# A change to a kernel

A Trainium2 kernel in raw Bass. Each change is traced through the code before it is run; then its result is given, and at the end why.

## The inputs

From the reference program:

~~~python
D_MODEL = 1024
BATCH = 1
SEQ = 1024
DEPTH = 1
DEC_BATCH = 8
DEC_SEQ = 8
PAST_LEN = 4096
PAGE_SIZE = 128
N_META = 16
MLA_HEADS = 8
MLA_Q_RANK = 256
MLA_KV_RANK = 128
MLA_NOPE = 64
MLA_ROPE = 32
MLA_V = 64
MLA_WIDTH = MLA_HEADS * MLA_V
MLA_SCALE = (MLA_NOPE + MLA_ROPE) ** -0.5
ROPE_THETA = 10000.0
Q_BLOCK = 128
HG_HEADS = 4
HG_DK = 128
HG_DV = 128
HG_WIDTH = HG_HEADS * HG_DV
HG_CHUNK = 64
N_EXPERTS = 64
TOP_K = 8
D_EXPERT = 256
D_SHARED = 256
ROUTED_SCALE = 2.5
MOE_BLOCK = 128
NORM_EPS = 1e-6
ALPHA = (2.0 * DEPTH) ** 0.25
BETA = (8.0 * DEPTH) ** -0.25
IN_SPLITS = (MLA_Q_RANK, MLA_KV_RANK, MLA_ROPE, HG_HEADS * HG_DK, HG_HEADS * HG_DK,
             HG_WIDTH, HG_WIDTH, D_MODEL, D_MODEL)
D_IN = MLA_Q_RANK + MLA_KV_RANK + MLA_ROPE + 2 * HG_HEADS * HG_DK + 2 * HG_WIDTH + 2 * D_MODEL
kernel_name = 'hybrid_mla_hgrn2_moe_step'
~~~

The reference program's inputs, by name, type and shape:

~~~text
x_prompt: float32 [1, 1024, 1024]
x_sample: float32 [8, 8, 1024]
cache_mla_ckv: float32 [1, 320, 128, 128]
cache_mla_krope: float32 [1, 320, 128, 32]
state_hgrn: float32 [1, 8, 4, 128, 128]
page_table: int32 [8, 32]
meta_tokens: float32 [16, 1024]
hg_lb_logits: float32 [2, 512]
w_in: float32 [1, 1024, 4512]
q_norm: float32 [1, 256]
kv_norm: float32 [1, 128]
w_uq: float32 [1, 256, 768]
w_uk: float32 [1, 128, 8, 64]
w_uv: float32 [1, 128, 8, 64]
hg_norm: float32 [1, 128]
w_br_mla: float32 [1, 512, 1024]
w_br_hg: float32 [1, 512, 1024]
w_out: float32 [1, 1024, 1024]
ln1_g: float32 [1, 1024]
ln1_b: float32 [1, 1024]
router_w: float32 [1, 1024, 64]
router_bias: float32 [1, 64]
w_exp_gate: float32 [1, 64, 1024, 256]
w_exp_up: float32 [1, 64, 1024, 256]
w_exp_down: float32 [1, 64, 256, 1024]
w_sh_gate: float32 [1, 1024, 256]
w_sh_up: float32 [1, 1024, 256]
w_sh_down: float32 [1, 256, 1024]
ln2_g: float32 [1, 1024]
ln2_b: float32 [1, 1024]
~~~

## The kernel

This version passes the check below. Parts that the changes do not touch are left out, as marked.

~~~python
import concourse.bass as bass
from concourse import mybir
# ... lines 3 to 8 stand in the diff
ACT = mybir.ActivationFunctionType
AX = mybir.AxisListType
DM, SEQ, N_META, SAMPLES, NEW, PAST, PAGE = 1024, 1024, 16, 8, 8, 4096, 128
HEADS, NOPE, ROPE, VDIM, QRANK, CKV = 8, 64, 32, 64, 256, 128
HGH, HGD = 4, 128
EXPERTS, TOPK, DEXP = 64, 8, 256
# ... lines 15 to 21 left out
T = TP + TS
NT = -(-T // 128)
LAST = T - 128 * (NT - 1)
# ... lines 25 to 27 left out
KD = DM // 128
# ... lines 29 to 34 left out
C_GB = C_GA + DM
D_IN = C_GB + DM
CAP = 192
HALF = CAP // 2
VCAP = -(-T // CAP) * CAP
KOVER = VCAP // CAP - 1
SLOTS = EXPERTS * VCAP + CAP
NBLK_MAX = EXPERTS + (T * TOPK) // CAP + 2
def rows(i):
    return 128 if i < NT - 1 else LAST
class Arena:
    def __init__(self, tensor, words):
        self.tensor, self.words, self.at = tensor, words, 0
    def take(self, *shape):
        n = int(np.prod(shape))
        v = self.tensor[:, self.at:self.at + n]
        self.at += n
        assert self.at <= self.words, (self.at, self.words)
        if len(shape) == 2:
# ... lines 54 to 59 stand in the diff
        self.eng, self.sem, self.n = eng, sem, 0
    def did(self, ins):
        ins.then_inc(self.sem, 1)
        self.n += 1
        return self.n
    def settle(self):
        self.eng.wait_ge(self.sem, self.n)
    def link(self, ins):
        self.did(ins)
        self.settle()
# ... lines 70 to 75 stand in the diff
    sq = arena.take(3, T)
    cosT, sinT = arena.take(T), arena.take(T)
    rstd = arena.take(T)
    cqT = arena.take(2, T)
    ra, rb = arena.take(T), arena.take(T)
# ... lines 81 to 86 left out
    sem = S.sem
# ... lines 88 to 108 left out
    def evacuated(eng, g):
        eng.wait_ge(group_free[g % 2], g // 2 + 1)
# ... lines 111 to 116 left out
    def _(sp):
        sp.dma_start(S.ident, I["c_ident"]).then_inc(consts, 16)
        for i in range(NT):
# ... lines 120 to 125 left out
            elif i < NT - 1:
# ... lines 127 to 130 left out
        for g, c in enumerate((C_Q, C_Q + 128, C_KV)):
# ... lines 132 to 138 left out
        for dst, dsts, src in ((O[2], O[5], S.ckv_rows), (O[3], O[6], krrow)):
            sp.dma_start(v(dst)[0:full].rearrange("(i p) c -> p i c", p=128), src[:, 0:NT - 1]).then_inc(kv_out, 16)
            sp.dma_start(v(dst)[full:TP], src[0:TAIL, NT - 1]).then_inc(kv_out, 16)
            sp.dma_start(w(dsts), src[TAIL:LAST, NT - 1]).then_inc(kv_out, 16)
        sp.wait_ge(kv_out, 6 * 16)
    @block.gpsimd
    def _(pool):
# ... lines 146 to 150 left out
        for dst, src in ((cosT, I["c_cos"]), (sinT, I["c_sin"]),
# ... lines 152 to 154 left out
            pool.dma_start(dst, src, allow_slow_non_contiguous=True).then_inc(w_small, 16)
# ... lines 156 to 162 left out
        pool.memset(S.ones, 1.0).then_inc(ones_ready, 1)
    @block.tensor
    def _(pe):
# ... lines 166 to 219 left out
        for q, (dst, w, first, n, p) in enumerate(row_banks):
# ... lines 221 to 224 left out
            src = S.ckvT if w == CKV else S.krT[0:ROPE]
# ... lines 226 to 229 left out
    def copy_xT(eng, i, g, copy):
        eng.wait_ge(x_turned, 2 * i + g + 1)
        src = PS[:, (2 * i + g) % 8].rearrange("p (k t) -> p k t", k=4)[:, :, 0:rows(i)]
        copy(S.xT[:, 4 * g:4 * g + 4, 128 * i:128 * i + rows(i)], src).then_inc(xT_ready[g], 1)
    @block.scalar
    def _(act):
        for i in range(NT):
            copy_xT(act, i, 0, act.copy)
        for g, (kind, a) in enumerate(groups):
# ... lines 239 to 250 left out
            elif kind == "qn":
                if a >= 2:
                    act.wait_ge(group_full, groups.index(("lat", 2 * (a - 2) + 1)) + 1)
                act.copy(col3(qn[:, a % 2]), bank3(g)).then_inc(group_free[g % 2], 1)
# ... lines 255 to 294 left out
        for q, (dst, w, first, n, p) in enumerate(row_banks):
# ... lines 296 to 299 left out
    arena.at = mark
def stage_prompt_attention(nc, S, I, O):
    arena, PS, sem = S.arena, S.psum, S.sem
    mark = arena.at
    QT = NT - 1
# ... lines 305 to 313 left out
    setup, wuv_in, krz_zero, krz_ready, bf_ready = sem("a_setup"), sem("a_wuv"), sem("a_krz0"), sem("a_krz"), sem("a_bf")
# ... lines 315 to 320 left out
    HI = QT - 4
# ... lines 322 to 341 left out
    def _(pe):
        pe.wait_ge(krz_ready, 4)
        pe.wait_ge(bf_ready, 2)
        pe.wait_ge(wuv_in, 16)
        with pe.Fori(0, HEADS // 2) as it:
# ... lines 347 to 365 left out
            def turn(w):
# ... lines 367 to 411 left out
    def copy_back(eng, g, copy):
        for i in range(g, QT, 2):
            eng.wait_ge(t_full, i + 1)
            copy(S.mlaT[:, :, 128 * i:128 * (i + 1)], PS[:, i].rearrange("p (k t) -> p k t", k=4)).then_inc(t_copied[g], 1)
    @block.scalar
    def _(act):
        act.wait_ge(krz_zero, 1)
        for j in range(4):
            act.copy(krz[ROPE * j:ROPE * (j + 1), j], S.krT[0:ROPE]).then_inc(krz_ready, 1)
        with act.Fori(0, HEADS // 2) as it:
            for step in range(W + 2):
                if step < W:
# ... lines 424 to 433 left out
                    src = PS[:, 2 * (w % 2):2 * (w % 2) + 2].rearrange("p b c -> p (b c)")[:, 0:keys]
                    act.activation(probs[:, w % 2, 0:keys], src, ACT.Exp, bias=nmax[:, w % 4:w % 4 + 1],
                                   accum_out=sums[:, w % 4:w % 4 + 1]).then_inc(p_ready, 1)
                if step >= 2:
                    w = step - 2
                    act.wait_ge(o_full, W * it + w + 1)
                    act.copy(oT, PS[:, 6, 0:128]).then_inc(o_copied, 1)
                if 1 <= step < W + 1:
# ... lines 442 to 444 left out
                    act.copy(probsT[:, 0:n].rearrange("p a b -> p (a b)"), PS[:, 4, 0:128 * n]).then_inc(lo_copied, 1)
        copy_back(act, 0, act.copy)
    @block.vector
    def _(dve):
        dve.memset(krz.rearrange("p a b -> p (a b)"), 0.0).then_inc(krz_zero, 1)
        dve.wait_ge(setup, 16)
        dve.tensor_copy(causal_b, causal).then_inc(bf_ready, 1)
        dve.tensor_copy(S.ident_b, S.ident).then_inc(bf_ready, 1)
        with dve.Fori(0, HEADS // 2) as it:
            for step in range(W + 3):
                if step < W:
# ... lines 456 to 458 left out
                    src = PS[:, 2 * (w % 2):2 * (w % 2) + 2].rearrange("p b c -> p (b c)")[:, 0:keys]
                    dve.tensor_reduce(nmax[:, w % 4:w % 4 + 1], src, AX.X, ALU.max, negate=True).then_inc(max_ready, 1)
# ... lines 461 to 475 left out
        first = 128 * QT
# ... lines 477 to 481 left out
        for h in range(HEADS):
            j = ROPE * (h % 4)
            src = S.qrope[j:j + ROPE, h // 4]
# ... lines 485 to 489 left out
    arena.at = mark
def stage_sample_attention(nc, S, I, O):
    arena, PS, sem = S.arena, S.psum, S.sem
# ... lines 493 to 511 left out
    consts, pages_in, bf_ready = sem("s_consts"), sem("s_pages"), sem("s_bf")
# ... lines 513 to 533 left out
    def _(pool):
        ckv = I["cache_mla_ckv"][0].rearrange("n (k r) c -> (n k) (r c)", r=16)
        kro = I["cache_mla_krope"][0].rearrange("n (k r) c -> (n k) (r c)", r=16)
        def load_pair(n):
            s = n % 2
            for hf in range(2):
                for e in range(2):
# ... lines 541 to 543 left out
                    pool.indirect_dma_start(out=past_c[:, s, at:at + 4].rearrange("p a c -> p (a c)"), out_offset=None,
                                            in_=ckv, in_offset=rows_of).then_inc(past_in[s][hf], 16)
                    pool.indirect_dma_start(out=past_r[:, s, at:at + 4].rearrange("p a c -> p (a c)"), out_offset=None,
                                            in_=kro, in_offset=rows_of).then_inc(past_in[s][hf], 16)
# ... lines 548 to 557 left out
    def _(pe):
        pe.wait_ge(bf_ready, 2)
# ... lines 560 to 568 left out
        def turn(s, g, done, n, before):
# ... lines 570 to 651 left out
    def _(act):
        def copy_scores(s, g, done, n):
            act.wait_ge(sc_full, done)
            act.copy(sc[:, s, 512 * g:512 * g + n], PS[:, 4 + g % 2, 0:n]).then_inc(sc_copied, 1)
# ... lines 656 to 659 left out
        def copy_turned(buf, g, done, n):
# ... lines 661 to 663 left out
            act.copy(buf[0:k, 0:w], PS[0:k, 6 + g % 2, 0:w]).then_inc(pt_copied, 1)
        act.wait_ge(bf_ready, 2)
# ... lines 666 to 671 left out
        with act.Fori(0, 2) as it:
            for s in range(2):
                for g in range(NG):
                    if g < GROUPS:
                        for e in range(2):
# ... lines 677 to 679 left out
                            act.copy(kT[:, g % 2, e], PS[:, e]).then_inc(ck_copied, 1)
# ... lines 681 to 697 left out
    def _(dve):
# ... lines 699 to 701 left out
        dve.tensor_copy(smask_b.rearrange("p a b -> p (a b)"), smask).then_inc(bf_ready, 1)
        dve.tensor_copy(tmask_b, tmask).then_inc(bf_ready, 1)
# ... lines 704 to 716 left out
        def scale(s, g, n):
            dve.tensor_scalar(sc[:, s, 512 * g:512 * g + n], sc[:, s, 512 * g:512 * g + n], rinv[:, s:s + 1], None,
                              ALU.mult).then_inc(scaled, 1)
# ... lines 720 to 752 left out
    arena.at = mark
def stage_recurrence_inputs(nc, S, I, O):
    arena, PS, sem = S.arena, S.psum, S.sem
# ... lines 756 to 762 left out
    row_full, row_free, sig_ready = sem("h_rf"), [sem("h_re0"), sem("h_re1")], sem("h_sig")
# ... lines 764 to 802 left out
    def _(act):
# ... lines 804 to 807 left out
        for g in range(2 * HGH):
            act.wait_ge(group_full, g + 1)
            if g % 2:
                act.activation(col3(S.hf[:, g // 2]), bank3(g), ACT.Sigmoid).then_inc(group_free[1], 1)
            else:
                act.copy(col3(S.hq[:, g // 2]), bank3(g)).then_inc(group_free[0], 1)
        for i in range(NT):
            r = rows(i)
            act.wait_ge(row_full, 2 * i + 1)
            act.copy(S.hrows[0:r, i, 0:512], PS[0:r, 2 * (i % 2)]).then_inc(row_free[0], 1)
# ... lines 818 to 820 left out
            act.activation(sig[0:r, i % 2], PS[0:r, 2 * (i % 2) + 1], ACT.Sigmoid).then_inc(sig_ready, 1)
    @block.vector
    def _(dve):
# ... lines 824 to 837 left out
        for i in range(NT):
            r = rows(i)
            dve.wait_ge(sig_ready, i + 1)
# ... lines 841 to 843 left out
    arena.at = mark
def stage_recurrence(nc, S, I, O):
    arena, PS, sem = S.arena, S.psum, S.sem
    mark = arena.at
    LV = 7
    FULL = NT - 1
# ... lines 850 to 896 left out
    def _(pe):
        def level(b, done, wait, n=128):
# ... lines 899 to 948 left out
        base = 8 * (FULL // 2)
        for l in range(5):
            if l:
                pe.wait_ge(lv_used[0], base + l)
            level(0, None, (grown[0], base + l) if l else (in_ready[0], FULL // 2 + 1), n)
        pe.wait_ge(grown[0], base + 5)
        turn_k(0, FULL, n)
        pe.wait_ge(lv_used[0], base + 5)
# ... lines 957 to 975 left out
    def _(act):
        def bring(b, of, n=128):
            act.copy(h3(Q[:, b], n), of(S.hq))
            act.copy(h3(TL[0][:, b], n), of(S.hf))
            act.activation(h3(K[:, b], n), of(S.hf), ACT.Copy, bias=1.0, scale=-1.0).then_inc(in_ready[b], 1)
# ... lines 981 to 987 left out
        with act.Fori(0, FULL // 2) as it:
            for b in range(2):
                bring(b, lambda v: v[:, :, bass.ds(128 * (2 * it + b), 128)])
            for b in range(2):
                act.wait_ge(kr_full, 2 * it + b + 1)
                act.copy(KR[:, b], PS[:, 4]).then_inc(kr_copied, 1)
            for b in range(2):
                out_norm(b, 2 * it + b + 1)
            for b in range(2):
                act.wait_ge(t_full, 2 * it + b + 1)
                act.copy(carrier[:, 16 + b:17 + b], S.ident[:, 0:1])
                act.copy(S.hq[:, :, bass.ds(128 * (2 * it + b), 128)], h3(PS[:, 6])).then_inc(t_copied, 1)
# ... lines 1000 to 1002 left out
        act.copy(KR[0:n, 0], PS[0:n, 4]).then_inc(kr_copied, 1)
        out_norm(0, FULL + 1, n)
        act.wait_ge(t_full, FULL + 1)
        act.copy(S.hq[:, :, 128 * FULL:T], h3(PS[:, 6], n)).then_inc(t_copied, 1)
    @block.vector
    def _(dve):
# ... lines 1009 to 1044 left out
        def new_state(st, bank, tot, u, last=True):
# ... lines 1046 to 1072 left out
        n, base = LAST, 8 * (FULL // 2)
        for l in range(4):
            take_level(0, l, base + l + 1, n)
            if l:
                dve.wait_ge(grown[0], base + l)
            grow(0, l, n)
        take_level(0, 4, base + 5, n, only=TAIL)
        dve.wait_ge(grown[0], base + 4)
# ... lines 1081 to 1096 left out
    arena.at = mark
def stage_merge(nc, S, I, O):
    arena, PS, sem = S.arena, S.psum, S.sem
# ... lines 1100 to 1105 left out
    unit_full, sig_ready, gated, merged_ready, table_set = sem("m_full"), sem("m_sig"), sem("m_gated"), sem("m_ready"), sem("m_table")
# ... lines 1107 to 1109 left out
    def _(sp):
        def load(s, cols):
            for at, rows_, c in ((0, I["w_in"][0], C_GA), (KD + BR, I["w_in"][0], C_GB)):
                sp.dma_start(w[:, s, at:at + KD], rows_[:, cols(c)].rearrange("(k p) n -> p k n", p=128)).then_inc(w_in[s], 16)
# ... lines 1114 to 1137 left out
    def _(act):
        with act.Fori(0, KD // 2) as it:
            for u in range(U):
# ... lines 1141 to 1143 left out
                act.activation(sb[:, u % 2], PS[:, 4 * (u % 2) + 2, 0:CH], ACT.Sigmoid).then_inc(sig_ready, 1)
    @block.vector
    def _(dve):
        for j in range(2):
            dve.memset(unused[:, j:j + 1], 0.0).then_inc(merged_ready, 1)
        with dve.Fori(0, KD // 2) as it:
            for u in range(U):
                s, n = u // NCH, u % NCH
                dve.wait_ge(sig_ready, U * it + u + 1)
                dve.tensor_tensor(sa[:, u % 2], sa[:, u % 2], PS[:, 4 * (u % 2) + 1, 0:CH], ALU.mult)
                dve.tensor_tensor(sb[:, u % 2], sb[:, u % 2], PS[:, 4 * (u % 2) + 3, 0:CH], ALU.mult).then_inc(gated, 1)
                dve.wait_ge(gated, U * it + u + 1)
# ... lines 1156 to 1158 left out
    arena.at = mark
def stage_route(nc, S, I, O):
    arena, PS, sem = S.arena, S.psum, S.sem
# ... lines 1162 to 1165 left out
    wr = arena.take(KD, EXPERTS)
# ... lines 1167 to 1177 left out
    before, before_b = arena.take(128), arena.take(64).bitcast(BF16)
    ones_b = arena.take(64).bitcast(BF16)
# ... lines 1180 to 1182 left out
    w_in, c_in, bf_ready = sem("o_w"), sem("o_c"), sem("o_bf")
# ... lines 1184 to 1191 left out
    def _(sp):
        sp.dma_start(wout, I["w_out"][0].rearrange("(k p) n -> p k n", p=128)).then_inc(w_in, 16)
        sp.dma_start(wr, I["router_w"][0].rearrange("(k p) n -> p k n", p=128)).then_inc(w_in, 16)
# ... lines 1195 to 1213 left out
        sp.dma_start(S.x1_dram[T + 128:T + CAP], S.x1[0:CAP - 128, 1]).then_inc(x1_out, 16)
        sp.wait_ge(x1_out, 16 * (NT + 2))
    @block.gpsimd
    def _(pool):
        for i in range(NT):
            pool.wait_ge(entry_ready, i + 1)
            for k in range(TOPK):
                pool.indirect_dma_start(out=S.table, out_offset=bass.IndirectOffsetOnAxis(ap=slot_i[0:rows(i), i % 2, k:k + 1], axis=0),
                                        in_=entry[0:rows(i), i % 2, k].bitcast(I32), in_offset=None).then_inc(scattered[i % 2], 16)
# ... lines 1223 to 1225 left out
    def _(pe):
# ... lines 1227 to 1235 left out
        def turn(i):
            r = rows(i)
            pe.wait_ge(x1_ready, i + 1)
            for g in range(2):
                if i:
                    pe.wait_ge(t_copied[g], i)
                for k in range(4):
                    ins = pe.transpose(PS[:, 4 + g, 128 * k:128 * k + r], S.x1[0:r, i, 512 * g + 128 * k:512 * g + 128 * (k + 1)], S.ident[0:r, 0:r])
                ins.then_inc(t_full, 1)
        def route(i):
# ... lines 1246 to 1250 left out
            for k in range(KD):
                ins = pe.matmul(PS[0:r, 6, 0:EXPERTS], S.xT[:, k, 128 * i:128 * i + r], wr[:, k], start=(k == 0), stop=(k == KD - 1))
            ins.then_inc(logit_full, 1)
        def places(i):
# ... lines 1255 to 1258 left out
            for j in range(i):
                pe.matmul(PS[0:r, 7, 0:EXPERTS], ones_b[:, 0:r], sel_b[:, j], start=(j == 0), stop=False)
            pe.matmul(PS[0:r, 7, 0:EXPERTS], before_b[0:r, 0:r], sel_b[0:r, i], start=(i == 0), stop=True).then_inc(place_full, 1)
        pe.wait_ge(w_in, 32)
        pe.wait_ge(bf_ready, 2)
        for i in range(NT + 2):
            if i < NT:
                mix(i)
            if 1 <= i <= NT:
                turn(i - 1)
# ... lines 1269 to 1272 left out
        for j in range(NT):
# ... lines 1274 to 1276 left out
            ins = pe.matmul(PS[:, 6, 0:EXPERTS], ones_b[0:r], sel_b[0:r, j], start=(j == 0), stop=(j == NT - 1))
        ins.then_inc(count_full, 1)
        pe.wait_ge(cols_ready, 1)
        for c in range(2):
            ins = pe.transpose(PS[0:1, 0, 128 * c:128 * (c + 1)], cols[:, c:c + 1], S.ident)
        ins.then_inc(tab_full, 1)
    def copy_back(eng, g, i, copy):
        eng.wait_ge(t_full, 2 * i + g + 1)
        copy(S.xT[:, 4 * g:4 * g + 4, 128 * i:128 * i + rows(i)],
             PS[:, 4 + g].rearrange("p (k t) -> p k t", k=4)[:, :, 0:rows(i)]).then_inc(t_copied[g], 1)
    @block.scalar
    def _(act):
        for i in range(NT + 1):
# ... lines 1290 to 1293 left out
            if i:
                r = rows(i - 1)
                copy_back(act, 0, i - 1, act.copy)
                act.wait_ge(logit_full, i)
                if i > 2:
                    act.wait_ge(entry_ready, i - 2)
                act.activation(score[0:r, (i - 1) % 2], PS[0:r, 6, 0:EXPERTS], ACT.Sigmoid).then_inc(score_ready, 1)
    @block.vector
    def _(dve):
# ... lines 1303 to 1309 stand in the diff
            y = S.x1[0:r, i]
            dve.wait_ge(mix_full, i + 1)
            dve.wait_ge(x_in[s], {0: 32, 8: 112}.get(i, 16 * (i // 2 + 1 + (1 - s))))
            dve.scalar_tensor_tensor(y, x[0:r, s], ALPHA, PS[0:r, 2 * s:2 * s + 2].rearrange("p b c -> p (b c)"),
# ... lines 1314 to 1321 left out
            own.link(dve.tensor_scalar(y, y, mv[0:r, s, 0:1], mv[0:r, s, 2:3], ALU.subtract, ALU.mult))
# ... lines 1323 to 1339 left out
        def enter(i):
            r, s = rows(i), i % 2
            dve.wait_ge(place_full, i + 1)
            own.link(dve.tensor_tensor(place[0:r, s], PS[0:r, 7, 0:EXPERTS], eoff[0:r], ALU.add))
# ... lines 1344 to 1349 left out
            own.did(dve.tensor_copy(entry[0:r, s, :, 0].bitcast(I32), token[0:r, i:i + 1].to_broadcast([r, TOPK])))
# ... lines 1351 to 1362 left out
        own.link(dve.tensor_scalar(over[:, 0], PS[:, 6, 0:EXPERTS], float(CAP), None, ALU.is_gt))
        for k in range(1, KOVER):
            own.link(dve.scalar_tensor_tensor(over[:, k], PS[:, 6, 0:EXPERTS], float(CAP * (k + 1)), over[:, k - 1], ALU.is_gt, ALU.add))
# ... lines 1366 to 1369 left out
        own.did(dve.tensor_scalar(cols[:, 0:1], cols[:, 2:3], float(EXPERTS - 1), None, ALU.min))
        own.link(dve.tensor_tensor(cols[:, 4:5], pid, cols[:, 3:4], ALU.subtract))
        own.link(dve.tensor_scalar(cols[:, 5:6], cols[:, 4:5], float(CAP), float(CAP), ALU.mult, ALU.add))
        own.link(dve.scalar_tensor_tensor(cols[:, 6:7], cols[:, 2:3], float(VCAP), cols[:, 5:6], ALU.mult, ALU.add))
        dve.tensor_scalar(cols[:, 1:2], cols[:, 6:7], float(EXPERTS * VCAP), None, ALU.min).then_inc(cols_ready, 1)
# ... lines 1375 to 1381 left out
    arena.at = mark
def stage_shared(nc, S, I, O):
    arena, PS, sem = S.arena, S.psum, S.sem
    mark = arena.at
    w = arena.take(2, KD, DEXP)
    wd = arena.take(2, DM)
    hT = arena.take(2, T)
    sg = arena.take(T)
    y = arena.take(3, DM)
    w_in, wd_in, full, gate_free = sem("d_w"), sem("d_wd"), sem("d_full"), sem("d_free")
    sig_ready, h_own, h_ready, row_full, y_ready, y_out = (sem("d_" + n) for n in ("sg", "ho", "hr", "rf", "yr", "yo"))
    y_out = [y_out, sem("d_yo1"), sem("d_yo2")]
# ... lines 1394 to 1399 left out
    def _(sp):
        for j, name in enumerate(("w_sh_gate", "w_sh_up")):
            sp.dma_start(w[:, j], I[name][0].rearrange("(k p) n -> p k n", p=128)).then_inc(w_in, 16)
        sp.dma_start(wd, I["w_sh_down"][0].rearrange("(k p) n -> p k n", p=128)).then_inc(wd_in, 16)
        for i in range(NT):
            sp.wait_ge(y_ready, i + 1)
            src = y[0:rows(i), i % 3]
            sp.dma_start(S.y_dram[128 * i:128 * i + rows(i)], src).then_inc(y_out[i % 3], 16)
            if i < 2:
                n = 128 if i == 0 else CAP - 128
                sp.dma_start(S.y_dram[T + 128 * i:T + 128 * i + n], y[0:n, i]).then_inc(y_out[i], 16)
        for j, n in enumerate((4, 4, 3)):
            sp.wait_ge(y_out[j], 16 * n)
    @block.tensor
    def _(pe):
        pe.wait_ge(w_in, 32)
        for g in range(4):
# ... lines 1417 to 1419 left out
            if g == 3:
                pe.wait_ge(h_ready, 1)
            for n in range(NCH):
                for k in range(KD):
                    ins = pe.matmul(bank3(g)[:, n], w[:, j, k, 128 * f:128 * (f + 1)], S.xT[:, k, CH * n:CH * (n + 1)],
                                    start=(k == 0), stop=(k == KD - 1))
            ins.then_inc(full, 1)
        pe.wait_ge(wd_in, 16)
        pe.wait_ge(h_ready, 2)
        for i in range(NT):
# ... lines 1430 to 1432 left out
            for c in range(2):
                for f in range(2):
                    ins = pe.matmul(PS[0:r, 2 * (i % 4) + c], hT[:, f, 128 * i:128 * i + r], wd[:, f, 512 * c:512 * (c + 1)],
# ... lines 1436 to 1438 left out
    def _(act):
        for f in range(2):
            act.wait_ge(full, 2 * f + 1)
            if f:
                act.wait_ge(h_ready, 1)
            act.activation(col3(sg), bank3(0), ACT.Sigmoid).then_inc(sig_ready, 1)
    @block.vector
    def _(dve):
        for f in range(2):
            dve.wait_ge(sig_ready, f + 1)
            dve.tensor_tensor(col3(sg), col3(sg), bank3(0), ALU.mult).then_inc(gate_free, 1)
            dve.wait_ge(gate_free, f + 1)
            dve.wait_ge(full, 2 * f + 2)
            dve.tensor_tensor(col3(hT[:, f]), col3(sg), bank3(1), ALU.mult).then_inc(h_ready, 1)
        for i in range(NT):
            r = rows(i)
            dve.wait_ge(row_full, i + 1)
            if i >= 3:
                dve.wait_ge(y_out[i % 3], 16 * (i // 3 + (1 if i % 3 < 2 else 0)))
            dve.scalar_tensor_tensor(y[0:r, i % 3], S.x1[0:r, i], ALPHA, PS[0:r, 2 * (i % 4):2 * (i % 4) + 2].rearrange("p b c -> p (b c)"),
                                     ALU.mult, ALU.add).then_inc(y_ready, 1)
# ... lines 1460 to 1485 stand in the diff
        last = last_pair(sp)
        def first_slot(n):
            return sp.value_load(S.blocks_i[0:1, 1, bass.ds(n, 1)], min_val=0, max_val=SLOTS - CAP)
        def expert(n):
            return sp.value_load(S.blocks_i[0:1, 0, bass.ds(n, 1)], min_val=0, max_val=EXPERTS - 1)
# ... lines 1491 to 1524 stand in the diff
        def gather(s, turn):
            pool.wait_ge(gi_in[s], 16 * (turn + 1))
            pool.sem_inc(passed, 1)
            for hf in range(2):
                pool.indirect_dma_start(out=xg[0:HALF, s, hf], out_offset=None, in_=S.x1_dram,
# ... lines 1530 to 1538 stand in the diff
            for hf in range(2):
                pool.indirect_dma_start(out=S.y_dram, in_=y[0:HALF, s, hf], in_offset=None, compute_op=ALU.add,
                                        out_offset=bass.IndirectOffsetOnAxis(ap=si[0:HALF, s, 2 * hf:2 * hf + 1].bitcast(I32), axis=0)
                                        ).then_inc(y_out[s], 16)
        def body(it, ends):
            for s in range(2):
                if not ends:
                    pool.wait_ge(xr_full, 4 * (2 * it + s + 1))
                    gather(s, it + 1)
                scatter(s, it)
            pool.wait_ge(y_out[1], 32 * (it + 1))
        gather(0, 0)
        gather(1, 0)
        with pool.Fori(0, last) as it:
            body(it, False)
        body(last, True)
# ... lines 1555 to 1593 stand in the diff
                gate_up(s, it)
                more = not (ends and s)
                nxt = (1, it) if s == 0 else (0, it + 1)
                for p in range(4):
                    if more:
                        turn(*nxt, p)
# ... lines 1600 to 1660 stand in the diff
    S.close(block)
    arena.at = mark
def stage_out(nc, S, I, O):
    arena, PS, sem = S.arena, S.psum, S.sem
    mark = arena.at
    y = arena.take(NT, DM)
    gb = arena.take(2, DM)
# ... lines 1668 to 1672 left out
    def _(sp):
# ... lines 1674 to 1677 left out
        for i in range(NT):
# ... lines 1679 to 1681 left out
            elif i < NT - 1:
# ... lines 1683 to 1700 left out
    def _(dve):
# ... lines 1702 to 1710 left out
        for i in range(NT):
# ... lines 1712 to 1716 left out
            own.link(dve.tensor_scalar(y[0:r, i], y[0:r, i], mv[0:r, i, 0:1], mv[0:r, i, 2:3], ALU.subtract, ALU.mult))
            if i == 0:
                dve.wait_ge(gb_in, 32)
            dve.tensor_tensor(y[0:r, i], y[0:r, i], gb[0:r, 0], ALU.mult).then_inc(scaled, 1)
    S.close(block)
    arena.at = mark
# ... lines 1723 to 1735 stand in the diff
        self.sems = []
    def block(self):
        self.open = self.nc.Block()
# ... lines 1739 to 1751 stand in the diff
        attention = a.at
        S.wuv = a.take(HEADS * VDIM)
        S.ckvT, S.krT = a.take(T), a.take(T)
        S.ckv_rows = a.take(NT, CKV)
        S.qs_c, S.qs_r = a.take(4, 128), a.take(4, 128)
        S.qt_c, S.qt_r = a.take(128), a.take(128)
        S.qslot_c, S.qslot_r = a.take(2, 128), a.take(2, 128)
        queries = a.at
        S.qlat = a.take(HEADS, T)
        S.qrope = a.take(2, T)
        stage_latents(nc, S, I, O)
        stage_prompt_attention(nc, S, I, O)
        a.at = queries
        stage_sample_attention(nc, S, I, O)
        S.recycle()
        a.at = attention
        S.hq = a.take(HGH, T)
        recurrence = a.at
        S.branches = S.big[:, branches:recurrence]
        S.hf = a.take(HGH, T)
        S.hrows = a.take(NT, 1024)
        S.gain_b = a.take(512)
        stage_recurrence_inputs(nc, S, I, O)
        stage_recurrence(nc, S, I, O)
        a.at = recurrence
# ... lines 1777 to 1785 stand in the diff
        stage_merge(nc, S, I, O)
        stage_route(nc, S, I, O)
# ... lines 1788 to 1794 stand in the diff
    half = ROPE // 2
    pos = np.concatenate([np.arange(TP), PAST + np.arange(TS) % NEW]).astype(np.float32)
    inv = (np.float32(10000.0) ** (-np.arange(half, dtype=np.float32) / np.float32(half))).astype(np.float32)
    ang = (inv[:, None] * pos[None, :]).astype(np.float32)
# ... lines 1799 to 1813 left out
    table = np.zeros((SLOTS, 2), np.int32)
    table[:, 0] = T + np.arange(SLOTS) % CAP
    main = np.stack([np.arange(EXPERTS), np.arange(EXPERTS) * VCAP])[None].astype(np.int32)
    token = (128 * np.arange(NT)[None, :] + k[:, None]).astype(np.int32)
    f = np.float32
    return {"c_table": table, "c_main": main, "c_token": token, "c_pid": k[:, None].astype(f),
            "c_before": (k[:, None] < k[None, :]).astype(f), "c_evens": (2 * np.arange(32))[None].astype(f),
            "c_eoff": np.broadcast_to((np.arange(EXPERTS) * VCAP).astype(f), (128, EXPERTS)),
# ... lines 1822 to 1827 left out
OUTS = [(1, SEQ, DM), (SAMPLES, NEW, DM), (1, 1, TP, CKV), (1, 1, TP, ROPE), (1, 1, HGH, HGD, HGD),
        (1, SAMPLES, NEW, CKV), (1, SAMPLES, NEW, ROPE), (1, SAMPLES, HGH, HGD, HGD)]
def kernel(**inputs):
# ... lines 1831 to 1833 left out
    arrays, I = {}, {}
    pt = inputs["page_table"]
    for name in ("ln1_g", "ln1_b", "ln2_g", "ln2_b", "router_bias"):
        inputs[name] = np.broadcast_to(inputs[name], (128, inputs[name].shape[1]))
    inputs = dict(inputs, hg_norm=np.tile(np.broadcast_to(inputs["hg_norm"], (128, HGD)), (1, HGH)), page_table=np.broadcast_to(pt.reshape(2 * SAMPLES, 16).T[:, None, :], (16, 8, 2 * SAMPLES)).reshape(128, -1))
    for name, a in {**inputs, **constants()}.items():
        a = np.ascontiguousarray(a)
        arrays[f"in_{name}"] = a
        I[name] = nc.dram_tensor(f"in_{name}", a.shape, mybir.dt.from_np(a.dtype), kind="ExternalInput").ap()
    O = [nc.dram_tensor(f"out_{i}", s, F32, kind="ExternalOutput").ap() for i, s in enumerate(OUTS)]
# ... lines 1844 to 1846 left out
~~~

## The check

Each version is built for the chip and then run in the instruction-level simulator with its race detector on. The run must end, and the outputs must be finite and agree with the reference within bounds. A version can fail by a data race, a semaphore race, a deadlock, NaN or inf, wrong values, a read of memory that it has not written, or a refusal by the build. The simulator fills memory that was never written with NaN and refuses most reads of bytes that still belong to an earlier tile. The race detector takes semaphore waits and drains, with what follows from them, as order. Queue order serves between TensorE's matmuls and transposes, except in the row-tile case below; on another engine it does not order a compute instruction's write after an earlier compute instruction's read, whatever the distance. It also counts as data races, when nothing orders them, two engines on one PSUM bank and 32-partition quadrant, reads included; two matmuls from different row tiles of one tiling mode into one bank and quadrant; and two Pool instructions in which different Q7 cores both read or both write the same 16 partitions, the cores being counted from each operand's start partition. A wait on an engine's compute instruction covers its earlier compute instructions. Most reads of SBUF or PSUM bytes last written under another tensor's name are refused, padding included.

## Change 1, to the kernel above

~~~diff
--- before.py
+++ after.py
@@ -3,6 +3,7 @@
 from contextlib import ExitStack
 import numpy as np
 F32 = mybir.dt.float32
+F32R = mybir.dt.float32r
 BF16 = mybir.dt.bfloat16
 I32 = mybir.dt.int32
 ALU = mybir.AluOpType
@@ -54,6 +55,8 @@
             v = v.rearrange("p (a b) -> p a b", a=shape[0])
         if len(shape) == 3:
             v = v.rearrange("p (a b c) -> p a b c", a=shape[0], b=shape[1])
+        if len(shape) == 4:
+            v = v.rearrange("p (a b c d) -> p a b c d", a=shape[0], b=shape[1], c=shape[2])
         return v
 class Steps:
     def __init__(self, eng, sem):
@@ -70,6 +73,7 @@
 def stage_latents(nc, S, I, O):
     arena, PS = S.arena, S.psum
     mark = arena.at
+    S.ones = arena.take(128)
     xrow = arena.take(3, DM)
     wcol = arena.take(2, KD, 128)
     wkr = arena.take(2, KD, ROPE)
@@ -1303,7 +1307,7 @@
         own = Steps(dve, own_s)
         dve.wait_ge(c_in, 16 * 9)
         dve.tensor_copy(before_b, before).then_inc(bf_ready, 1)
-        dve.tensor_copy(ones_b, S.ones).then_inc(bf_ready, 1)
+        dve.memset(ones_b, 1.0).then_inc(bf_ready, 1)
         own.link(dve.memset(one, 1.0))
         def norm(i):
             r, s = rows(i), i % 2
@@ -1460,26 +1464,35 @@
     S.close(block)
     arena.at = mark
 def stage_experts(nc, S, I, O):
-    arena, PS, sem = S.arena, S.psum, S.sem
+    arena, split, PS, sem = S.arena, S.split, S.psum, S.sem
     mark = arena.at
-    wgu = arena.take(2, 2 * KD, DEXP)
-    wd = arena.take(2, 2, DM)
+    raw = arena.take(2, 3, 2 * DM)
     xg = arena.take(2, 2, DM)
-    xgT = arena.take(2, 2 * KD, HALF)
-    sg = arena.take(2, 2, CAP)
-    h = arena.take(2, 2, CAP)
+    sg, h32 = arena.take(2, CAP), arena.take(2, CAP)
     y = arena.take(2, 2, DM)
     gi, si = arena.take(2, 4), arena.take(2, 4)
     spare = arena.take(8)
-    wgu_in, wd_in, gi_in, si_in = ([sem(f"e_{n}{s}") for s in range(2)] for n in ("wgu", "wd", "gi", "si"))
-    xg_in, y_out = ([sem(f"e_{n}{s}") for s in range(2)] for n in ("xg", "yo"))
-    xr_full, xr_copied = sem("e_xrf"), [sem("e_xrc0"), sem("e_xrc1")]
-    gate_full, up_full, sig_ready, gated, h_ready = (sem("e_" + n) for n in ("gf", "uf", "sg", "gg", "hr"))
-    part_full, part_copied = sem("e_pf"), [sem("e_pc0"), sem("e_pc1")]
+    wr = split.take(2, 3, 2, 2 * DM)
+    xr = split.take(2, 2 * KD, HALF)
+    hr = split.take(2, 2, CAP + 128 - HALF)
+    raw_in = [[sem(f"e_{n}{s}") for s in range(2)] for n in ("wg", "wu", "wd")]
+    gi_in, si_in, xg_in, y_out = ([sem(f"e_{n}{s}") for s in range(2)] for n in ("gi", "si", "xg", "yo"))
+    rounded, parted = ([sem(f"e_{n}{j}") for j in range(3)] for n in ("hi", "lo"))
+    xr_full, xr_rounded, xr_parted = sem("e_xrf"), sem("e_xrh"), [sem("e_xrl0"), sem("e_xrl1")]
+    gate_full, up_full, sig_ready, gated, h_made, h_ready = (sem("e_" + n) for n in ("gf", "uf", "sg", "gg", "hm", "hr"))
+    part_full, part_copied, zeros = sem("e_pf"), sem("e_pc"), sem("e_zero")
     passed = sem("e_passed")
-    DBANK = (2, 3, 6, 7)
+    DBANK = (2, 3, 7, 3)
+    FREED = (1, 4, 3, 6)
+    UBANK = (5, 6)
+    HI, LO = 0, 1
+    GATE, UP, DOWN = 0, 1, 2
     def last_pair(eng):
         return eng.value_load(S.pairs_i[0:1, 0:1], min_val=EXPERTS // 2 - 1, max_val=NBLK_MAX // 2 - 1)
+    def quarter(v, hf, g):
+        return v[:, KD * hf + 4 * g:KD * hf + 4 * (g + 1)]
+    def bank4(g):
+        return PS[:, g, 0:4 * HALF].rearrange("p (k t) -> p k t", k=4)
     block = S.block()
     @block.sync
     def _(sp):
@@ -1491,34 +1504,31 @@
         def entries(dst, sems, s, first):
             sp.dma_start(dst[0:HALF, s].rearrange("p (h w) -> p h w", h=2).bitcast(I32),
                          S.table[bass.ds(first, CAP)].rearrange("(h p) w -> p h w", p=HALF)).then_inc(sems[s], 16)
-        def gate_up(s, e):
-            for j, name in enumerate(("w_exp_gate", "w_exp_up")):
-                sp.dma_start(wgu[:, s, KD * j:KD * (j + 1)],
-                             I[name][0, bass.ds(e, 1)].rearrange("a (k p) n -> p (a k) n", p=128)).then_inc(wgu_in[s], 16)
-        def down(s, e):
-            sp.dma_start(wd[:, s], I["w_exp_down"][0, bass.ds(e, 1)].rearrange("a (k p) n -> p (a k) n", p=128)).then_inc(wd_in[s], 16)
+        def weights(s, j, e):
+            name = ("w_exp_gate", "w_exp_up", "w_exp_down")[j]
+            src = I[name][0, bass.ds(e, 1)].rearrange("a (k p) n -> p (a k) n", p=128)
+            sp.dma_start(raw[:, s, j].rearrange("p (k n) -> p k n", k=KD if j < DOWN else 2), src).then_inc(raw_in[j][s], 16)
         for s in range(2):
             entries(gi, gi_in, s, first_slot(s))
         for s in range(2):
-            gate_up(s, s)
-            down(s, s)
-            entries(si, si_in, s, first_slot(s))
+            for j in range(3):
+                weights(s, j, s)
         with sp.Fori(0, last) as it:
-            first = [first_slot(2 * it + 2 + s) for s in range(2)]
+            first = [first_slot(2 * it + s) for s in range(4)]
             e = [expert(2 * it + 2 + s) for s in range(2)]
             for s in range(2):
                 n = 2 * it + s
                 sp.wait_ge(xg_in[s], 32 * (it + 1))
-                entries(gi, gi_in, s, first[s])
-                sp.wait_ge(up_full, n + 1)
-                gate_up(s, e[s])
-                if s:
-                    sp.wait_ge(y_out[0], 32 * (it + 1))
-                    entries(si, si_in, 0, first[0])
-                sp.wait_ge(part_full, 4 * (n + 1))
-                down(s, e[s])
-            sp.wait_ge(y_out[1], 32 * (it + 1))
-            entries(si, si_in, 1, first[1])
+                entries(gi, gi_in, s, first[2 + s])
+                for j in range(3):
+                    sp.wait_ge(parted[j], n + 1)
+                    weights(s, j, e[s])
+                sp.wait_ge(y_out[s], 32 * it)
+                entries(si, si_in, s, first[s])
+        ends = [first_slot(2 * last + s) for s in range(2)]
+        for s in range(2):
+            sp.wait_ge(y_out[s], 32 * last)
+            entries(si, si_in, s, ends[s])
     @block.gpsimd
     def _(pool):
         last = last_pair(pool)
@@ -1530,9 +1540,7 @@
                                         in_offset=bass.IndirectOffsetOnAxis(ap=gi[0:HALF, s, 2 * hf:2 * hf + 1].bitcast(I32), axis=0)
                                         ).then_inc(xg_in[s], 16)
         def scatter(s, turn):
-            n = 2 * turn + s
-            for c in range(2):
-                pool.wait_ge(part_copied[c], 2 * n + 4)
+            pool.wait_ge(part_copied, 4 * (2 * turn + s) + 8)
             if s:
                 pool.wait_ge(y_out[0], 32 * (turn + 1))
             pool.sem_inc(passed, 1)
@@ -1555,39 +1563,50 @@
     @block.tensor
     def _(pe):
         last = last_pair(pe)
+        def passes(out, w, x, first, final):
+            for j, (a, b) in enumerate(((HI, HI), (HI, LO), (LO, HI))):
+                ins = pe.matmul(out, w(a), x(b), start=(first and j == 0), stop=(final and j == 2))
+            return ins
         def turn(s, turn_, r, first=False):
             n = 2 * turn_ + s
             hf, g = r // 2, r % 2
             if r == 0:
                 pe.wait_ge(xg_in[s], 32 * (turn_ + 1))
             if not (first and r < 2):
-                pe.wait_ge(xr_copied[g], 2 * n + hf)
+                pe.wait_ge(xr_parted[g], 2 * n + hf)
             for k in range(4):
                 ins = pe.transpose(PS[:, g, HALF * k:HALF * (k + 1)], xg[0:HALF, s, hf, 512 * g + 128 * k:512 * g + 128 * (k + 1)],
                                    S.ident[0:HALF, 0:HALF])
             ins.then_inc(xr_full, 1)
         def gate_up(s, turn_):
             n = 2 * turn_ + s
-            pe.wait_ge(wgu_in[s], 32 * (turn_ + 1))
             for g in range(2):
-                pe.wait_ge(xr_copied[g], 2 * n + 2)
-            x = xgT[:, s].rearrange("p (h k) t -> p k h t", h=2)
+                pe.wait_ge(xr_parted[g], 2 * n + 2)
+            x = [xr[:, part].rearrange("p (h k) t -> p k h t", h=2) for part in range(2)]
             for j in range(2):
+                pe.wait_ge(parted[j], n + 1)
                 for f in range(2):
                     for k in range(KD):
-                        ins = pe.matmul(PS[:, 4 + j, CAP * f:CAP * (f + 1)], wgu[:, s, KD * j + k, 128 * f:128 * (f + 1)], x[:, k],
-                                        start=(k == 0), stop=(k == KD - 1))
-                ins.then_inc((gate_full, up_full)[j], 1)
+                        at = DEXP * k + 128 * f
+                        out = PS[:, UBANK[f], 0:CAP] if j == UP else PS[:, 4, CAP * f:CAP * (f + 1)]
+                        ins = passes(out, lambda part: wr[:, s, j, part, at:at + 128],
+                                     lambda part: x[part][:, k], k == 0, k == KD - 1)
+                    if j == UP:
+                        ins.then_inc(up_full, 1)
+                    elif f == 1:
+                        ins.then_inc(gate_full, 1)
         def down(s, turn_, p):
             n = 2 * turn_ + s
             hf, c = p // 2, p % 2
             if p == 0:
-                pe.wait_ge(h_ready, n + 1)
-                pe.wait_ge(wd_in[s], 16 * (turn_ + 1))
-            pe.wait_ge(part_copied[c], 2 * n + 1 + hf)
+                pe.wait_ge(parted[DOWN], n + 1)
+            pe.wait_ge(part_copied, 4 * n + FREED[p])
             for f in range(2):
-                ins = pe.matmul(PS[0:HALF, DBANK[p]], h[:, s, f, HALF * hf:HALF * (hf + 1)], wd[:, s, f, 512 * c:512 * (c + 1)],
-                                start=(f == 0), stop=(f == 1))
+                if p == 0:
+                    pe.wait_ge(h_ready, 2 * n + f + 1)
+                at = DM * f + 512 * c
+                ins = passes(PS[:, DBANK[p]], lambda part: hr[:, part, f, HALF * hf:HALF * hf + 128],
+                             lambda part: wr[:, s, DOWN, part, at:at + 512], f == 0, f == 1)
             ins.then_inc(part_full, 1)
         def body(it, ends):
             for s in range(2):
@@ -1600,61 +1619,92 @@
                     down(s, it, p)
         for r in range(4):
             turn(0, 0, r, first=True)
+        pe.wait_ge(zeros, 4)
         with pe.Fori(0, last) as it:
             body(it, False)
         body(last, True)
-    def copy_quarter(eng, s, turn_, r, copy):
-        hf, g = r // 2, r % 2
-        eng.wait_ge(xr_full, 4 * (2 * turn_ + s) + r + 1)
-        copy(xgT[:, s, KD * hf + 4 * g:KD * hf + 4 * (g + 1)], PS[:, g, 0:4 * HALF].rearrange("p (k t) -> p k t", k=4)).then_inc(xr_copied[g], 1)
-    def copy_part(eng, s, turn_, p, scale):
-        n = 2 * turn_ + s
-        hf, c = p // 2, p % 2
-        if hf == 0:
-            eng.wait_ge(si_in[s], 16 * (turn_ + 1))
-        eng.wait_ge(part_full, 4 * n + p + 1)
-        scale(y[0:HALF, s, hf, 512 * c:512 * (c + 1)], PS[0:HALF, DBANK[p]], si[0:HALF, s, 2 * hf + 1:2 * hf + 2]).then_inc(part_copied[c], 1)
     @block.scalar
     def _(act):
         last = last_pair(act)
+        def round_weights(s, turn_, j):
+            act.wait_ge(raw_in[j][s], 16 * (turn_ + 1))
+            act.copy(wr[:, s, j, HI], raw[:, s, j]).then_inc(rounded[j], 1)
+        def round_quarter(s, turn_, r):
+            hf, g = r // 2, r % 2
+            act.wait_ge(xr_full, 4 * (2 * turn_ + s) + r + 1)
+            act.copy(quarter(xr[:, HI], hf, g), bank4(g)).then_inc(xr_rounded, 1)
+        def part(s, turn_, p):
+            hf, c = p // 2, p % 2
+            if p == 0:
+                act.wait_ge(si_in[s], 16 * (turn_ + 1))
+            act.wait_ge(part_full, 4 * (2 * turn_ + s) + p + 1)
+            act.activation(y[0:HALF, s, hf, 512 * c:512 * (c + 1)], PS[0:HALF, DBANK[p]], ACT.Copy,
+                           scale=si[0:HALF, s, 2 * hf + 1:2 * hf + 2]).then_inc(part_copied, 1)
         def body(it, ends):
             for s in range(2):
-                n = 2 * it + s
-                act.wait_ge(gate_full, n + 1)
-                act.activation(sg[:, s].rearrange("p f t -> p (f t)"), PS[:, 4, 0:2 * CAP], ACT.Sigmoid).then_inc(sig_ready, 1)
                 nxt = (1, it) if s == 0 else (0, it + 1)
-                for hf in range(2):
-                    if not (ends and s):
-                        copy_quarter(act, *nxt, 2 * hf, act.copy)
-                    copy_part(act, s, it, 2 * hf, lambda o, i, w: act.activation(o, i, ACT.Copy, scale=w))
-        copy_quarter(act, 0, 0, 0, act.copy)
-        copy_quarter(act, 0, 0, 2, act.copy)
-        for j in range(2):
-            act.copy(spare[:, j:j + 1], S.ident[:, 0:1]).then_inc(part_copied[0], 1)
+                more = not (ends and s)
+                if more:
+                    round_weights(*nxt, GATE)
+                    round_weights(*nxt, UP)
+                act.wait_ge(gate_full, 2 * it + s + 1)
+                act.activation(sg.rearrange("p f t -> p (f t)"), PS[:, 4, 0:2 * CAP], ACT.Sigmoid).then_inc(sig_ready, 1)
+                if more:
+                    round_weights(*nxt, DOWN)
+                for p in range(4):
+                    if more:
+                        round_quarter(*nxt, p)
+                    part(s, it, p)
+        for r in range(4):
+            round_quarter(0, 0, r)
+        for j in range(3):
+            round_weights(0, 0, j)
+        for j in range(4):
+            act.copy(spare[:, j:j + 1], S.ident[:, 0:1]).then_inc(part_copied, 1)
         with act.Fori(0, last) as it:
             body(it, False)
         body(last, True)
     @block.vector
     def _(dve):
         last = last_pair(dve)
+        def part_weights(s, turn_, j):
+            dve.wait_ge(rounded[j], 2 * turn_ + s + 1)
+            dve.tensor_tensor(wr[:, s, j, LO], raw[:, s, j], wr[:, s, j, HI].bitcast(F32), ALU.subtract).then_inc(parted[j], 1)
+        def part_quarter(s, turn_, r):
+            hf, g = r // 2, r % 2
+            dve.wait_ge(xr_rounded, 4 * (2 * turn_ + s) + r + 1)
+            dve.tensor_tensor(quarter(xr[:, LO], hf, g), bank4(g), quarter(xr[:, HI], hf, g).bitcast(F32), ALU.subtract).then_inc(xr_parted[g], 1)
         def body(it, ends):
             for s in range(2):
                 n = 2 * it + s
-                sgs, hs = (v[:, s].rearrange("p f t -> p (f t)") for v in (sg, h))
+                nxt = (1, it) if s == 0 else (0, it + 1)
+                more = not (ends and s)
+                if more:
+                    part_weights(*nxt, GATE)
+                    part_weights(*nxt, UP)
                 dve.wait_ge(sig_ready, n + 1)
+                sgs = sg.rearrange("p f t -> p (f t)")
                 dve.tensor_tensor(sgs, sgs, PS[:, 4, 0:2 * CAP], ALU.mult).then_inc(gated, 1)
                 dve.wait_ge(gated, n + 1)
-                dve.wait_ge(up_full, n + 1)
-                dve.tensor_tensor(hs, sgs, PS[:, 5, 0:2 * CAP], ALU.mult).then_inc(h_ready, 1)
-                nxt = (1, it) if s == 0 else (0, it + 1)
-                for hf in range(2):
-                    if not (ends and s):
-                        copy_quarter(dve, *nxt, 2 * hf + 1, dve.tensor_copy)
-                    copy_part(dve, s, it, 2 * hf + 1, lambda o, i, w: dve.tensor_scalar(o, i, w, None, ALU.mult))
-        copy_quarter(dve, 0, 0, 1, dve.tensor_copy)
-        copy_quarter(dve, 0, 0, 3, dve.tensor_copy)
-        for j in range(2):
-            dve.memset(spare[:, 2 + j:3 + j], 0.0).then_inc(part_copied[1], 1)
+                for f in range(2):
+                    dve.wait_ge(up_full, 2 * n + f + 1)
+                    up = PS[:, UBANK[f], 0:CAP]
+                    dve.tensor_tensor(hr[:, HI, f, 0:CAP], sg[:, f], up, ALU.mult).then_inc(h_made, 1)
+                    dve.tensor_tensor(h32[:, f], sg[:, f], up, ALU.mult).then_inc(h_made, 1)
+                    dve.wait_ge(h_made, 4 * n + 2 * f + 2)
+                    dve.tensor_tensor(hr[:, LO, f, 0:CAP], h32[:, f], hr[:, HI, f, 0:CAP].bitcast(F32), ALU.subtract).then_inc(h_ready, 1)
+                    if more and f == 0:
+                        part_weights(*nxt, DOWN)
+                if more:
+                    for r in range(4):
+                        part_quarter(*nxt, r)
+        for part in range(2):
+            for f in range(2):
+                dve.tensor_scalar(hr[:, part, f, CAP:], S.ident[:, 0:128 - HALF], 0.0, None, ALU.mult).then_inc(zeros, 1)
+        for r in range(4):
+            part_quarter(0, 0, r)
+        for j in range(3):
+            part_weights(0, 0, j)
         with dve.Fori(0, last) as it:
             body(it, False)
         body(last, True)
@@ -1723,13 +1773,20 @@
 class State:
     def __init__(self, nc, ctx):
         self.nc, self.ctx = nc, ctx
-        self.big = ctx.enter_context(nc.sbuf_tensor("big", [128, ARENA], F32))
+        self.base = Arena(ctx.enter_context(nc.sbuf_tensor("base", [128, BASE], F32)), BASE)
+        self.parts = ctx.enter_context(ExitStack())
+        self.big = self.parts.enter_context(nc.sbuf_tensor("big", [128, ARENA], F32))
         self.psum = ctx.enter_context(nc.psum_tensor("banks", [128, 8, 512], F32))
         self.arena = Arena(self.big, ARENA)
         self.sems = []
     def sem(self, name):
         self.sems.append(self.nc.alloc_semaphore(name))
         return self.sems[-1]
+    def repart(self):
+        self.parts.close()
+        self.split = Arena(self.parts.enter_context(self.nc.sbuf_tensor("split", [128, SPLIT], F32R)), SPLIT)
+        self.big = self.parts.enter_context(self.nc.sbuf_tensor("rest", [128, ARENA - SPLIT], F32))
+        self.arena = Arena(self.big, ARENA - SPLIT)
     def recycle(self):
         self.nc.clear_and_free_semaphores(self.sems)
         self.nc.all_engine_barrier()
@@ -1739,13 +1796,17 @@
         return self.open.__enter__()
     def close(self, block):
         self.open.__exit__(None, None, None)
-ARENA = 53200
+BASE = 128 + 64 + 4 * EXPERTS + 8
+ARENA = 53200 - BASE
+SPLIT = 2 * 3 * 2 * 2 * DM + 2 * 2 * KD * HALF + 4 * (CAP + 128 - HALF)
 def build(nc, I, O):
     with ExitStack() as ctx:
         S = State(nc, ctx)
         a = S.arena
-        S.ident, S.ones = a.take(128), a.take(128)
-        S.ident_b = a.take(64).bitcast(BF16)
+        S.ident = S.base.take(128)
+        S.ident_b = S.base.take(64).bitcast(BF16)
+        S.blocks_i = S.base.take(2, 2 * EXPERTS).bitcast(I32)
+        S.pairs_i = S.base.take(1).bitcast(I32)
         S.xT = a.take(KD, T)
         branches = a.at
         S.mlaT = a.take(4, T)
@@ -1777,9 +1838,6 @@
         S.table = nc.dram_tensor("slot_table", [SLOTS, 2], I32).ap()
         S.x1_dram = nc.dram_tensor("x1_rows", [T + CAP, DM], F32).ap()
         S.y_dram = nc.dram_tensor("y_rows", [T + CAP, DM], F32).ap()
-        S.blocks_i = a.take(2, 2 * EXPERTS).bitcast(I32)
-        S.pairs_i = a.take(1).bitcast(I32)
-        moe = a.at
         S.x1 = a.take(NT, DM)
         kept = a.at
         S.merged = a.take(KD, T)
@@ -1788,7 +1846,7 @@
         S.recycle()
         a.at = kept
         stage_shared(nc, S, I, O)
-        a.at = moe
+        S.repart()
         stage_experts(nc, S, I, O)
         stage_out(nc, S, I, O)
 def constants():
~~~

### Trace

1. Hunks in order.
 - `F32R` and a four-axis `Arena.take` are added.
 - `S.ones` moves into `stage_latents`' arena. `ones_b` is set by `memset`.
 - `stage_experts` gets `raw`, the split buffers `wr`, `xr`, `hr`, new semaphores, and `DBANK`/`FREED`/`UBANK`.
 - SP reloads `raw` on `parted` and moves the `si` loads. Pool scatters on one `part_copied`.
 - PE runs three fp32r passes. ACT makes HI parts and scales rows; DVE makes LO parts and h.
 - `State` gets `base`, `parts`, `repart`. `ident`, `ident_b`, `blocks_i`, `pairs_i` go to `base`.

2. Space. `BASE` = 128+64+256+8 = 456 words and `ARENA` = 52744. Together they are 53200 words, 212800 bytes, under the limit of about 208 KiB, and equal to the former total. `SPLIT` = 24576+3072+896 = 28544, matching the three `split.take` calls. `rest` has 24200 words. Experts take 12288+4096+384+384+4096+16+8 = 21272. `stage_out` takes 9216+2048 plus small tiles. Earlier attention stages have 136 words less, and latents 264 less. The printed latents takes reach 46752 of 52744 with some lines left out, so that total cannot be formed; the growth is small.

3. Names after `repart()`. Are bytes of `big` read as `split` or `rest`? `ident`, `blocks_i` and `pairs_i` live in `base`, which stays open. `raw`, `gi`, `si` come by DMA, and `xg` is written and read on 96 partitions. `hr` columns 192 to 223 are written by four `tensor_scalar(... 0.0 ...)` over 32 columns, and PE waits `zeros` 4. `stage_out` takes `S.arena`, now the new one. The printed readers of `S.ones` are gone after latents; `ones_b` has its own memset. Every printed new read has a writer under its own name.

4. Operands. fp32r tiles are written by ACT copy or DVE arithmetic with fp32r output, and both matmul operands are fp32r. Stationary slices have 128 columns: for hf=1, `hr` 96 to 223, inside 224. Moving sizes are 192 and 512. Outputs are 192 fp32 columns, or 512, exactly one bank. DVE subtracts take at most one PSUM input. `raw` views are 8x256 or 2x1024; `at` = 256k+128f or 1024f+512c fits both. The Trainium skill gives no fp32r producer rule beyond these; nothing printed conflicts.

5. Transpose banks 0 and 1. ACT reads bank g, increments `xr_rounded`; DVE then reads it and increments `xr_parted[g]`. PE's next write waits `2 * n + hf`: block 0, r=2 waits 1; block 1, r=0 waits 2; block 5, r=3 waits 11. Each equals the earlier uses of that bank, so ACT and DVE readers never meet a write or each other.

6. `xr` is single. Can ACT overwrite block n's rows while gate/up still reads them? ACT waits for `xr_full` of n+1, whose transposes follow `gate_up(n)` on PE. The Trainium skill's TensorE page says matmuls complete in program order. DVE's LO write waits `xr_rounded`, hence inherits that order.

7. Banks 4, 5, 6. Gate's two groups run one after the other in bank 4, so the second `start` cannot harm an unfinished sum. ACT reads bank 4 after `gate_full`, DVE after `sig_ready`. Up f=0 is in 5 and f=1 in 6, so DVE reads 5 while PE fills 6. `gate_up(n+1)` waits `xr_parted[g]` 2n+4, incremented by DVE after all its reads of 4, 5, 6.

8. Down banks. `part_copied` starts with 4 from `spare`. Bank 2, p=0: the previous part is number 4+4(n-1)+1 = 4n+1, and `FREED[0]` is 1. Bank 3, p=1: previous user p=3 of n-1 gives 4n+4. Bank 7 gives 4n+3. Bank 3 again at p=3: part 1 of n gives 4n+6. All match (1,4,3,6). Pool's 4n+8 is the last part of block n.

9. `wr` and `raw`. ACT writes `wr[s']` HI for n+1 at the start of body n. It has already passed `part_full` 4n, which covers PE's last reads of block n-1, the same slot. DVE LO follows `rounded`. SP rewrites `raw[:, s, j]` after `parted[j]` n+1; that increment follows the ACT read through `rounded`. Only one DMA per `raw_in[j][s]` is in flight.

10. h path. `h_made` grows by 4 a block; the wait 4n+2f+2 covers both products of half f. Is the rewrite of `h32` ordered after its previous read on DVE? The read precedes `xr_parted`, PE waits for that before block n+1, and DVE waits `up_full` from it. `hr` rewrites are ordered by the same `up_full`, since `down(n)` precedes it on PE. `sg` is rewritten by ACT after `gate_full` n+1, ordered likewise.

11. `si` and `y`. In trip it, `si[s]` loads after `y_out[s]` 32*it: trip 0 needs 0, trip 1 needs 32. ACT's `part` waits `si_in[s]` 16(it+1), so `y[s]` is written only after its former scatter. The removed preload is replaced by the first-trip load with `first[s]`, block 2it+s; `gi` uses `first[2+s]`. After the loop `ends` supplies the last pair, bringing `si_in` to 16(last+1).

12. Could SP, now waiting `parted` before `si`, block the ring? Trip 0, s=0: `parted` 1 comes from the prologue, then `si[0]`. s=1: `parted[0]`, `[1]` reach 2 at the start of DVE body 0, `parted[DOWN]` after up f=0; none needs `si`. ACT rounds DOWN before its first `part`. Trip 1: `raw_in[j][0]` 32 was queued in trip 0, Pool's gather(0,1) precedes scatter(0,0), whose `y_out[0]` 32 lets `si[0]` load.

13. Engine rings. PE turn p=2 of the next block needs quarter 0 split; ACT rounds it before part 0, DVE does it after both `h_ready`. Down 0 needs both `h_ready`, which need `up_full` and the next block's weights rounded, which ACT does before its first `part`. Prologue: PE r=2 waits for DVE quarter 0, reached after the zeros. Last trip: s=0 prepares (1,last), whose weights SP queued in trip last-1; s=1 skips. `blocks_i` indices reach 2*last+1, at most 111 of 128. No cycle appears.

14. Values. HI·HI+HI·LO+LO·HI drops only LO·LO, so precision should hold.

15. Nothing printed fails. The riskiest new access is ACT overwriting single-buffered `xr`, closed by `act.wait_ge(xr_full, 4 * (2 * turn_ + s) + r + 1)`. The residual doubt is the build's handling of fp32r, the slightly smaller early arena, and a reader of `S.ones` in unprinted lines. A pass is forecast.

Verdict before the run: it passes the check (chance of passing: 77 in 100).

### Result

The version passed the check.

## Why change 1 passed

A near version failed with a data race:

~~~text
PsumBankConflict: PSUM bank conflict (core 0): DVE READ(banks) and the earlier PE WRITE(banks) both use PSUM bank 5, partitions 0-31, and nothing orders them: the earlier instruction is PE instruction #4323 and engine DVE is only synchronized with PE instructions through #4304.
Prior Instruction I-7418 :  PE Matmult out=[dt.float32@banks_set+2752:[[4096, 128], [1, 192]]] in=[dt.float32r@split_set+25152:[[28544, 128], [768, 2], [1, 96]], dt.float32r@split_set+5760:[[28544, 128], [1, 128]]] start_tensor_calc=False stop_tensor_calc=False tile_size=(128, 128) tile_position=(0, 0) 
[cut]
~~~

From that version to this one:

~~~diff
--- before.py
+++ after.py
@@ -1483,5 +1483,7 @@
     part_full, part_copied, zeros = sem("e_pf"), sem("e_pc"), sem("e_zero")
     passed = sem("e_passed")
-    DBANK = (2, 3, 6, 7)
+    DBANK = (2, 3, 7, 3)
+    FREED = (1, 4, 3, 6)
+    UBANK = (5, 6)
     HI, LO = 0, 1
     GATE, UP, DOWN = 0, 1, 2
@@ -1587,5 +1589,6 @@
                     for k in range(KD):
                         at = DEXP * k + 128 * f
-                        ins = passes(PS[:, 4 + j, CAP * f:CAP * (f + 1)], lambda part: wr[:, s, j, part, at:at + 128],
+                        out = PS[:, UBANK[f], 0:CAP] if j == UP else PS[:, 4, CAP * f:CAP * (f + 1)]
+                        ins = passes(out, lambda part: wr[:, s, j, part, at:at + 128],
                                      lambda part: x[part][:, k], k == 0, k == KD - 1)
                     if j == UP:
@@ -1598,5 +1601,5 @@
             if p == 0:
                 pe.wait_ge(parted[DOWN], n + 1)
-            pe.wait_ge(part_copied, 4 * n + p + 1)
+            pe.wait_ge(part_copied, 4 * n + FREED[p])
             for f in range(2):
                 if p == 0:
@@ -1686,5 +1689,5 @@
                 for f in range(2):
                     dve.wait_ge(up_full, 2 * n + f + 1)
-                    up = PS[:, 5, CAP * f:CAP * (f + 1)]
+                    up = PS[:, UBANK[f], 0:CAP]
                     dve.tensor_tensor(hr[:, HI, f, 0:CAP], sg[:, f], up, ALU.mult).then_inc(h_made, 1)
                     dve.tensor_tensor(h32[:, f], sg[:, f], up, ALU.mult).then_inc(h_made, 1)
~~~

The easiest place to break is the up projection, which now signals `up_full` once per half so that DVE can start on half f=0 while PE computes f=1.

In the near version both halves lay in bank 5. The message's write at `banks_set+2752` is 5·512+192, the f=1 half. Its weight offset 5760 is 4096+256·6+128 and its moving offset 25152 is 24576+96·6, so it is the HI·HI pass of UP, k=6, f=1. DVE was ordered only through PE #4304, and 4304+19=4323 fits 3·6+1 matmuls into f=1. So #4304 is the last matmul of f=0, where `up_full` rises. The DVE read of half 0 is not named by line, but likely is one of the two multiplies after `dve.wait_ge(up_full, 2 * n + f + 1)`.

Disjoint columns do not help. The check and the Trainium skill's PSUM page both forbid two engines on one bank and quadrant without order.

`UBANK = (5, 6)` puts the halves in separate banks. Taking bank 6 from down leaves it three banks for four parts; `DBANK = (2, 3, 7, 3)` lets bank 3 serve p=1 and p=3. `FREED = (1, 4, 3, 6)` keeps that right: p=3 waits for 4n+6, which is 4 seeds, 4n earlier parts and parts 0 and 1 of block n. Reuse of 5 and 6 waits for `xr_parted[g]` 2n+4, which DVE increments after its reads.

On a chip. No chip run of this version is shown, and a pass in the simulator leaves that open.

The trace in hindsight. The forecast was right. Step 7 decided it: "Up f=0 is in 5 and f=1 in 6, so DVE reads 5 while PE fills 6", with step 8 for the reused down bank.

The space sums, the four `FREED` counts, the `h_made` waits and the index limit 111 recount as written.

Step 14 is partly a guess: it treats the parts as exact apart from LO·LO, although LO is itself written as fp32r. The run settles only that the result meets the bounds. The run also settles step 15's doubts about the build's handling of fp32r, the smaller early arena and an unprinted reader of `S.ones`. Step 2 left the latents total open because lines are left out.

To carry over. When one completion signal on a PSUM result is split into per-part signals, check that each part has its own bank or 32-partition quadrant, since disjoint columns of one bank and quadrant still collide when nothing orders them. Then recount the free waits of any bank that another user had to give up or share.
